# A change to a kernel

A Trainium2 kernel in raw Bass. Each change is traced through the code before it is run; then its result is given, and at the end why.

## The inputs

From the reference program:

~~~python
D_MODEL = 1024
BATCH = 1
SEQ = 512
DEPTH = 1
MEM_LEN = 256
HEAD_DIM = 64
EPS = 1e-6
A_HEADS = 6
A_PATTERNS = ((128, 1), (512, 4), (2048, 16))
N_BUCKETS = 32
REL_MAX_DIST = 2048
B_HEADS = 4
B_KEY_DIM = 64
B_VAL_DIM = 96
B_CHUNK = 64
C_HEADS = 4
N_EXPERTS = 64
TOP_K = 8
N_GROUPS = 8
TOPK_GROUPS = 4
EXPERT_HIDDEN = 256
SHARED_HIDDEN = 256
ROUTED_SCALE = 2.5
MOE_BLOCK = 128
A_WIDTH = A_HEADS * HEAD_DIM
B_QK_WIDTH = B_HEADS * B_KEY_DIM
B_WIDTH = B_HEADS * B_VAL_DIM
C_WIDTH = C_HEADS * HEAD_DIM
N_BRANCHES = 3
IN_SPLITS = (A_WIDTH, A_WIDTH, A_WIDTH, B_QK_WIDTH, B_QK_WIDTH, B_WIDTH, B_WIDTH, C_WIDTH, N_BRANCHES * D_MODEL)
IN_WIDTH = sum(IN_SPLITS)
kernel_name = 'hybrid_dilated_hgrn2_memxattn_moe_block'
_drawn_inputs = setup_inputs
def setup_inputs(seed: int = 0) -> dict:
    key = jax.random.key(seed)
    ks = jax.random.split(key, 24)
    f32 = jnp.float32
    def nrm(k, shape, scale):
        return jax.random.normal(k, shape, f32) * scale
    def gain(k, shape):
        return 1.0 + 0.02 * jax.random.normal(k, shape, f32)
    L = DEPTH
    return {
        'x': nrm(ks[0], (BATCH, SEQ, D_MODEL), 1.0),
        'mem': nrm(ks[1], (BATCH, MEM_LEN, D_MODEL), 1.0),
        'attn_norm_g': gain(ks[2], (L, D_MODEL)),
        'w_in': nrm(ks[3], (L, D_MODEL, IN_WIDTH), D_MODEL ** -0.5),
        'q_norm_a': gain(ks[4], (L, HEAD_DIM)),
        'k_norm_a': gain(ks[5], (L, HEAD_DIM)),
        'rel_bias': nrm(ks[6], (N_BUCKETS, A_HEADS), 0.1),
        'lb_logits': nrm(ks[7], (DEPTH + 1, B_QK_WIDTH), 0.5),
        'out_norm_b': gain(ks[8], (L, B_WIDTH)),
        'mem_norm_g': gain(ks[9], (L, D_MODEL)),
        'w_mem_kv': nrm(ks[10], (L, D_MODEL, 2 * C_WIDTH), D_MODEL ** -0.5),
        'q_norm_c': gain(ks[11], (L, HEAD_DIM)),
        'k_norm_c': gain(ks[12], (L, HEAD_DIM)),
        'w_branch_a': nrm(ks[13], (L, A_WIDTH, D_MODEL), A_WIDTH ** -0.5),
        'w_branch_b': nrm(ks[14], (L, B_WIDTH, D_MODEL), B_WIDTH ** -0.5),
        'w_branch_c': nrm(ks[15], (L, C_WIDTH, D_MODEL), C_WIDTH ** -0.5),
        'w_out': nrm(ks[16], (L, D_MODEL, D_MODEL), D_MODEL ** -0.5),
        'ffn_norm_g': gain(ks[17], (L, D_MODEL)),
        'w_router': nrm(ks[18], (L, D_MODEL, N_EXPERTS), D_MODEL ** -0.5),
        'router_bias': nrm(ks[19], (L, N_EXPERTS), 0.01),
        'w_exp_up': nrm(ks[20], (L, N_EXPERTS, D_MODEL, 2 * EXPERT_HIDDEN), D_MODEL ** -0.5),
        'w_exp_down': nrm(ks[21], (L, N_EXPERTS, EXPERT_HIDDEN, D_MODEL), EXPERT_HIDDEN ** -0.5),
        'w_shared_up': nrm(ks[22], (L, D_MODEL, 2 * SHARED_HIDDEN), D_MODEL ** -0.5),
        'w_shared_down': nrm(ks[23], (L, SHARED_HIDDEN, D_MODEL), SHARED_HIDDEN ** -0.5),
    }
def setup_inputs(seed=0):
    import zlib
    import numpy as np
    out = dict(_drawn_inputs(seed))
    spreads = {}
    factors = {'q_norm_a': 3.409, 'mem_norm_g': 2.954, 'q_norm_c': 3.559}
    for name, (base, spread) in spreads.items():
        noise = np.random.default_rng([zlib.crc32(name.encode()), seed]).standard_normal(out[name].shape)
        drawn = base * np.exp(spread * noise) if base else spread * noise
        out[name] = __import__('jax').numpy.asarray(drawn.astype(out[name].dtype))
    for name, factor in factors.items():
        out[name] = (out[name] * factor).astype(out[name].dtype)
    return out
~~~

## The kernel

This version passes the check below. Parts that the changes do not touch are left out, as marked.

~~~python
from contextlib import ExitStack
import numpy as np
import concourse.bass as bass
from concourse import mybir
F32 = mybir.dt.float32
F32R = mybir.dt.float32r
I32 = mybir.dt.int32
U32 = mybir.dt.uint32
ALU = mybir.AluOpType
ACT = mybir.ActivationFunctionType
AX = mybir.AxisListType
P = 128
D, T, M = 1024, 512, 256
KD, NT, NM = D // P, T // P, M // P
HD = 64
AW, BK, BV, CW = 6 * HD, 4 * HD, 4 * 96, 4 * HD
# ... lines 17 to 19 left out
E, FH = 64, 256
# ... lines 21 to 26 left out
UNITS = 2 * NT
EARLY = 3 * KD - (A_PAIRS + C_PAIRS) * UNITS // 2
ROWS = 96
DMA_ENGINES = 16
SHARE = ROWS // DMA_ENGINES
# ... lines 32 to 38 stand in the diff
SETS = E // PER
TO_INT = 12582912.0
def shape_constants():
    i = np.arange(P)
    r, c = i[:, None], i[None, :]
# ... lines 44 to 51 left out
    last = np.where(times > 0, np.log(np.maximum(times, 1)), MASKED)
    tokens = np.stack([i + P * t - NO_TOKEN for t in range(NT) for _ in range(SETS)], 1)
    engine, turn, share = np.arange(DMA_ENGINES), np.arange(TURN), np.arange(SHARE)
# ... lines 55 to 64 left out
def ahead(n, last):
    return min(max(BLOCKS * (TURN - n) - LEAD, 0), BLOCKS) if last else BLOCKS
def view(a, *shape):
    names = "abcd"[:len(shape)]
    return a if len(shape) == 1 else a.rearrange(
        f"p ({' '.join(names)}) -> p {' '.join(names)}", **dict(zip(names[1:], shape[1:])))
def bcast(a, *shape):
    return a.broadcast_to(list(shape))
def build(nc, io, out, const, u_dram, table_dram, debug=None):
    ctx = ExitStack()
    with ctx:
        def sem(name):
            return ctx.enter_context(nc.semaphore(name))
        words = 53200
        arena_base = -(-nc.sbuf_base // 32) * 32
        arena = ctx.enter_context(nc.sbuf_tensor("arena", [P, words], F32))
        top = [0]
        def at(offset, *shape):
            return view(arena[:, offset:offset + int(np.prod(shape))], *shape)
# ... lines 84 to 89 left out
        ident, flip, counting, before, ones, level = (square[:, n, :] for n in range(6))
# ... lines 91 to 95 left out
        x_at = take(NT, D)
        x_tok = at(x_at, NT, D)
        hT_at = take(KD, T)
        bias_at = take(6, T)
        bias = at(bias_at, 6, T)
        ring_at = take(3, KD, T)
        gates_at = take(3 * KD, T)
        gates = at(gates_at, 3 * KD, T)
        qa_at, ka_at, va_at = take(NT, AW), take(NT, AW), take(NT, AW)
        qa, ka, va = (at(o, NT, AW) for o in (qa_at, ka_at, va_at))
# ... lines 106 to 129 left out
        rec = gates_at + 4096
# ... lines 131 to 135 left out
        o_gate = at(gates_at + 2048, NT, BV)
        c_sq = at(gates_at, 1536)
        ffn_gain = at(bias_at + 1024, D)
        u_tok = at(gates_at + 4096, NT, D)
# ... lines 140 to 144 left out
        def rounded(name, offset, *shape):
            n = int(np.prod(shape))
            tensor = nc.alloc_sbuf_tensor_at(name, [P, n], F32R, offset=arena_base + 4 * offset)
            return view(tensor[:, 0:n], *shape)
        def rounded_pair(name, offsets, *shape):
            return [rounded(f"{name}_{part}", o, *shape) for part, o in zip(("high", "low"), offsets)]
        hT = rounded_pair("hT", (hT_at, x_at), KD, T)
        memT = rounded_pair("memT", (gates_at, gates_at + 2048), KD, M)
        yT = rounded_pair("yT", (ka_at, hT_at), KD, T)
        mixT_halves = [rounded_pair(f"mixT{h}", (gates_at + 2048 * h, staging_at + 2048 * h), KD // 2, T) for h in range(2)]
        mixT = [[mixT_halves[k // 4][part][:, k % 4, :] for k in range(KD)] for part in range(2)]
        uT = rounded_pair("uT", (hT_at, ka_at), KD, T)
# ... lines 157 to 159 left out
        front_raw = [arena[:, ring_at + 2048 * n:ring_at + 2048 * (n + 1)] for n in range(2)]
        front_split = [rounded(f"front_split{n}", ring_at + 4096 * (n + 1), 2, 2048) for n in range(2)]
        s_up_split = [rounded(f"s_up_split{n}", o, 2, 2048) for n, o in enumerate((gates_at + 8192, gates_at))]
        r_sig = at(ib_at + 2 * 256, T)
        w_high = rounded("w_high", ib_at + 7 * 256, NT, E)
# ... lines 165 to 167 left out
        fold = rounded("fold", logits_at + 2048, SHARE, ROWS)
        deal_more = at(logits_at + 2048 + SHARE * ROWS, TURN * DMA_ENGINES + PER)
        dealt_to = view(deal_more[:, 0:TURN * DMA_ENGINES], TURN, DMA_ENGINES)
        own = deal_more[:, TURN * DMA_ENGINES:TURN * DMA_ENGINES + PER]
        lo_hot = rounded("lo_hot", gates_at + 4096, NT, E, DMA_ENGINES)
        half_words = 2 * SETS * SHARE * 3 * PER
# ... lines 174 to 182 stand in the diff
        hidT = rounded("hidT", logits_at + 2048 + 768, 2, 2, 2 * ROWS)
        hid = at(qa_at, 2, FH)
        e_tanh = at(qa_at + 512, 2, FH)
        e_act = at(qa_at + 1024, 2, FH)
# ... lines 187 to 190 left out
        ps = [ctx.enter_context(nc.psum_tensor(f"bank{n}", [P, 512], F32)) for n in range(8)]
        c_in = [sem(f"const_in{n}") for n in range(12)]
        x_in = [sem(f"x_in{t}") for t in range(NT)]
        mem_in = sem("mem_in")
        front_in = [sem(f"front_in{s}") for s in range(2)]
        front_high, front_low, front_used = map(sem, ("front_high", "front_low", "front_used"))
        f_done, f_high, f_low, gains_done, gains_out = map(sem, ("f_done", "f_high", "f_low", "gains_done", "gains_out"))
        table_out, hankel_in = sem("table_out"), sem("hankel_in")
        x_squared, x_rooted, x_normed, mem_normed = map(sem, ("x_squared", "x_rooted", "x_normed", "mem_normed"))
        unit_done, unit_out = sem("unit_done"), sem("unit_out")
        v_step = sem("v_step")
        lb_in_exp, lb_exp = sem("lb_in_exp"), sem("lb_exp")
        f_exp, f_ready, q_tanh, log_ready = map(sem, ("f_exp", "f_ready", "q_tanh", "log_ready"))
        diff_ready, expo_ready, kq_ready = map(sem, ("diff_ready", "expo_ready", "kq_ready"))
        level_done, level_taken = sem("level_done"), sem("level_taken")
        inc_done, state_ready = sem("inc_done"), sem("state_ready")
        qk_summed, qk_rooted = sem("qk_summed"), sem("qk_rooted")
        o_summed, o_rooted, og_tanh, c_summed, c_rooted = map(sem, ("o_summed", "o_rooted", "og_tanh", "c_summed", "c_rooted"))
        staged, pair_done, pair_out = map(sem, ("staged", "pair_done", "pair_out"))
        qk_done, max_ready, exp_done, pT_done, pT_out, pv_done, y_done = map(
            sem, ("qk_done", "max_ready", "exp_done", "pT_done", "pT_out", "pv_done", "y_done"))
        gate_done, gate_tanh, gate_out = map(sem, ("gate_done", "gate_tanh", "gate_out"))
        x_again, s_down_in = sem("x_again"), sem("s_down_in")
        yT_done, yT_high, yT_low, mix_done, mix_taken, mixed, mixT_high, mixT_low = map(
            sem, ("yT_done", "yT_high", "yT_low", "mix_done", "mix_taken", "mixed", "mixT_high", "mixT_low"))
        x1_done, x1_ready, x1_squared, x1_rooted, u_ready = map(sem, ("x1_done", "x1_ready", "x1_squared", "x1_rooted", "u_ready"))
        u_stored, uT_done, uT_high, uT_low, router_high, router_low = map(
            sem, ("u_stored", "uT_done", "uT_high", "uT_low", "router_high", "router_low"))
# ... lines 219 to 225 stand in the diff
        gather_in = [sem(f"gather_in{n}") for n in range(2)]
        gT_done, gT_high, gT_low = map(sem, ("gT_done", "gT_high", "gT_low"))
        tanh_done, act_ready, hid_ready, hidT_done, hidT_high, hidT_low = map(
            sem, ("tanh_done", "act_ready", "hid_ready", "hidT_done", "hidT_high", "hidT_low"))
        y_ready, added = map(sem, ("y_ready", "added"))
        groups = [("qf", QB, 512), ("qa", QA, AW), ("ka", KA, AW), ("va", VA, AW), ("ib", IB, BV), ("og", OG, BV),
                  ("kv", None, 2 * CW), ("qc", QC, CW)]
        G0, B0, O0, S0 = 16, 28, 32, 36
# ... lines 234 to 237 left out
        def raw_block(w):
            a, b = block_shape(w)
            return view(front_raw[w % 2][:, 0:a * b], a, b)
        def split_block(w):
            a, b = block_shape(w)
            both = s_up_split[w - S0] if w >= S0 else front_split[w % 2]
            return [view(both[:, part, 0:a * b], a, b) for part in range(2)]
# ... lines 245 to 250 left out
        for kind, k in plan:
            if kind == "group":
                units += [(groups[k][0], t) for t in range(tiles_of.get(groups[k][0], NT))]
            elif kind not in ("level", "increments"):
                units.append((kind, k))
        number = {u: n for n, u in enumerate(units)}
# ... lines 257 to 259 left out
        def one(e):
            return slice(e, e + 1) if isinstance(e, int) else bass.ds(e, 1)
# ... lines 262 to 275 left out
        def _(sp):
# ... lines 277 to 288 left out
            def load_block(w):
                if w >= 2:
                    sp.wait_ge(front_low, w - 1)
# ... lines 292 to 295 left out
                elif w < B0:
                    src = w_in[:, :, GATES + 256 * (w - G0):GATES + 256 * (w - G0 + 1)]
                elif w < O0:
                    src = w_branch[:, :, 256 * (w - B0):256 * (w - B0 + 1)]
                elif w < S0:
                    half, k0 = (w - O0) // 2, 4 * (w % 2)
                    src = w_out[:, k0:k0 + 4, half * 512:(half + 1) * 512]
                else:
                    src = w_sup[:, 4 * (w - S0):4 * (w - S0) + 4, :]
# ... lines 305 to 318 left out
            with sp.Fori(0, (B0 - G0) // 2 - 1) as i:
                for q in range(2):
                    sp.wait_ge(front_low, i * 2 + (G0 + q + 1))
# ... lines 322 to 333 left out
            for w in range(O0, S0 + 2):
                load_block(w)
            for t in range(NT):
                sp.wait_ge(u_ready, t + 1)
                sp.dma_start(u_dram[t * P:(t + 1) * P, :], u_tok[:, t, :]).then_inc(u_stored, 16)
            sp.wait_ge(x1_done, 2 * NT)
            sp.dma_start(s_down_w[:, :, :], w_sdn).then_inc(s_down_in, 16)
            up_src = io["w_exp_up"][0].rearrange("e (p j k) n -> p e j (k n)", p=P, j=2)
            dn_src = io["w_exp_down"][0].rearrange("e (p k) n -> p e (k n)", p=P)
            def load_expert(e, n, u0):
# ... lines 344 to 369 stand in the diff
            sp.wait_ge(routed, 1)
            fullest = sp.value_load(most_i[0:1, 0:1], min_val=0, max_val=T)
# ... lines 372 to 378 stand in the diff
        def _(pool):
            pool.memset(eps, EPS).then_inc(c_in[8], 1)
            pool.wait_ge(c_in[8], 1)
            pool.memset(rel[32:33, :], 1.0).then_inc(c_in[8], 1)
            for n, name in enumerate(("q_norm_a", "k_norm_a", "q_norm_c", "k_norm_c")):
                for half in range(2):
                    pool.dma_start(gain_rows[16 + n:17 + n, half * HD:(half + 1) * HD], io[name]).then_inc(c_in[1], 16)
# ... lines 386 to 392 left out
            def wait_pass(semaphore, r, scale, plus):
                if isinstance(r, int):
# ... lines 395 to 406 left out
            def scatter(e, r):
                wait_pass(y_ready, r, E, e + 1)
                if not isinstance(r, int) or e >= 1:
# ... lines 410 to 413 left out
            def expert_pass(r):
                wait_pass(index_ready, r, 1, 1)
                for e in range(3):
                    gather(e, r)
                for e in range(E):
                    if e + 3 < E:
                        gather(e + 3, r)
                    if isinstance(r, int) and e == 0:
                        pool.wait_ge(out_stored, 16 * NT)
                    scatter(e, r)
                wait_pass(added, r, 16 * E, 16 * E)
            pool.wait_ge(u_stored, 16 * NT)
            expert_pass(0)
            pool.reg_mov(turn, 0)
            fullest = pool.value_load(most_i[0:1, 0:1], min_val=0, max_val=T)
            with pool.If(fullest > ROWS):
                with pool.Fori(1, PASSES) as r:
                    with pool.If(fullest > r * ROWS):
                        pool.reg_add(turn, turn, 1)
                        expert_pass(r)
        @block.scalar
        def _(act):
            def copy(o, i, **kw):
                return nc.scalar.activation(o, i, ACT.Copy, **kw)
            def high_block(w):
                if w >= S0:
                    act.wait_ge(*((mixed, KD) if w == S0 else (x1_done, 2 * NT)))
                elif w >= 2:
                    act.wait_ge(*used(w - 2))
                act.wait_ge(front_in[w % 2], 16 * (w // 2 + 1))
                copy(split_block(w)[0], raw_block(w)).then_inc(front_high, 1)
# ... lines 445 to 453 left out
            copy(gains[:, 0:24], ps[3][:, 0:24]).then_inc(gains_out, 1)
            high_block(0)
            act.wait_ge(gains_out, 1)
            def feature_major(f):
                act.wait_ge(f_done, f + 1)
                dst, src = (hT[0][:, f, :], ps[4 + f % 4][:, :]) if f < KD else (memT[0][:, f - KD, :], ps[4 + f % 4][:, 0:M])
                copy(dst, src, scale=gains[:, f:f + 1]).then_inc(f_high, 1)
# ... lines 461 to 463 left out
            for k in range(2):
                act.wait_ge(unit_done, k + 1)
                copy(table[0:6, k * T:min(SPAN, (k + 1) * T)], ps[k][0:6, 0:min(T, SPAN - k * T)]).then_inc(unit_out, 1)
# ... lines 467 to 469 left out
            for t in range(NM):
                nc.scalar.activation(at(gates_at + t * D, D), mem[:, t, :], ACT.Square,
# ... lines 472 to 475 left out
            def exponents(j):
# ... lines 477 to 484 left out
                elif j == LEVELS:
# ... lines 486 to 500 left out
            def take_unit(kind, k):
# ... lines 502 to 504 left out
                if kind == "qf":
                    ins = copy((qT, fT)[k // 2][:, k % 2, :], bank[:, :])
                elif kind == "bias":
                    ins = copy(bias[:, k, :], bank[:, :])
                elif kind == "kv":
                    ins = copy(kv[:, k, :], bank[:, :])
                elif kind == "kdT":
                    ins = copy(kdT[:, k, :], bank[:, 0:3 * P])
                elif kind == "o":
                    ins = copy(o_tok[:, k, :], bank[:, 0:BV])
                else:
                    dst, width = token_major[kind]
                    ins = copy(dst[:, k, :], bank[:, 0:width])
                ins.then_inc(unit_out, 1)
            for g, (kind, _, _) in enumerate(groups):
# ... lines 520 to 560 left out
            def attention(i, dilated):
# ... lines 562 to 564 left out
                copy(qkT[:, 0, :], ps[0][:, :], scale=gains[:, (16 if dilated else 18):(17 if dilated else 19)]).then_inc(pair_out, 1)
                width = T if dilated else M
                copy(qkT[:, 1, 0:width], ps[1][:, 0:width], scale=gains[:, (17 if dilated else 19):(18 if dilated else 20)]).then_inc(pair_out, 1)
# ... lines 568 to 574 left out
                for j in range(UNITS):
# ... lines 576 to 579 left out
                    copy(probsT[:, j % 2, 0:keys], ps[4][:, 0:keys]).then_inc(pT_out, 1)
                    if j % 2 == 0:
                        gate(j // 2, i * 4 + (pairs * 4 + EARLY + j // 2 + 1))
                    if j in (2, 7):
                        q = j // 7
                        act.wait_ge(front_in[q], i * 16 + 16 * (pairs + (G0 + EARLY // 2 + 2) // 2 + 1))
                        copy(split_block(G0 + q)[0], raw_block(G0 + q)).then_inc(front_high, 1)
            with act.Fori(0, A_PAIRS) as i:
                attention(i, True)
            with act.Fori(0, C_PAIRS) as i:
                attention(i, False)
            for k in range(KD):
                act.wait_ge(yT_done, k + 1)
                copy(yT[0][:, k, :], ps[k % 4][:, :]).then_inc(yT_high, 1)
            act.wait_ge(c_in[10], 16)
            copy(routerT[0], w_router).then_inc(router_high, 1)
            for m in range(KD):
                act.wait_ge(mixed, m + 1)
                copy(mixT[0][m], gates[:, KD + m, :]).then_inc(mixT_high, 1)
                if m % 2:
                    high_block(B0 + m // 2 + 2)
            for w in (O0 + 2, O0 + 3, S0):
# ... lines 602 to 609 left out
            for t in range(NT):
                act.wait_ge(uT_done, t + 1)
                for half in range(2):
                    copy(uT[0][:, 4 * half:4 * half + 4, t * P:(t + 1) * P],
                         view(ps[2 * (t % 2) + half][:, :], 4, P)).then_inc(uT_high, 1)
            high_block(S0 + 1)
            act.wait_ge(r_done, 1)
            nc.scalar.activation(r_sig[0:E, :], ps[4][0:E, :], ACT.Tanh, scale=0.5).then_inc(r_tanh, 1)
            for t in range(NT):
                act.wait_ge(s_up, t + 1)
                nc.scalar.activation(s_hid[:, t, :], ps[t][:, 0:FH], ACT.Tanh, scale=0.5).then_inc(s_tanhed, 1)
            def shared():
                for t in range(NT):
                    act.wait_ge(s_hidT_done, t + 1)
                    if t >= 2:
                        act.wait_ge(s_down, 2 * (t - 1))
                    copy(s_hidT[t % 2], ps[6 - t % 2][:, 0:2 * P]).then_inc(s_hidT_out, 1)
# ... lines 627 to 641 stand in the diff
                    copy(gatheredT[:, n % 2, 0, 4 * half:4 * half + 4, :],
                         view(ps[half][:, 0:4 * ROWS], 4, ROWS)).then_inc(gT_high, 1)
            def gate_tanh_of(n, m, used):
                act.wait_ge(block_used, used)
                nc.scalar.activation(e_tanh[0:ROWS, n % 2, :], ps[2 + 3 * (n % 2)][0:ROWS, 0:FH], ACT.Tanh,
                                     scale=0.5).then_inc(tanh_done, 1)
            def result(n, m, used):
                act.wait_ge(block_used, used)
                if not isinstance(m, int) or m >= 2:
                    act.wait_ge(added, m * 16 - 16)
                copy(y_out[0:ROWS, n % 2, 0:512], ps[4][0:ROWS, :])
                copy(y_out[0:ROWS, n % 2, 512:1024], ps[6][0:ROWS, :]).then_inc(y_ready, 1)
            def expert(n, m, u, round0, start=False, last=False):
                q, blocks = BLOCKS * n + LEAD, ahead(n, last)
                act.wait_ge(hidT_done, m + 1)
                copy(hidT[:, n % 2, 0, :], ps[3][:, 0:2 * ROWS]).then_inc(hidT_high, 1)
                if not start:
                    result(n + 1, m - 1, u + 2)
                for j in range(min(blocks, 2)):
                    high(q + j, u + (LEAD + j), round0)
                if not last or n + 1 < TURN:
                    gate_tanh_of(n + 1, m + 1, u + 4)
                if not last or n + 2 < TURN:
                    high_tokens(n + 2, m + 2)
                if blocks > 2:
                    high(q + 2, u + (LEAD + 2), round0)
            def expert_pass(m0, u0, rounds, between=None, r=0):
                if between:
                    between()
                else:
                    high(0, u0, rounds)
                    act.wait_ge(set_done, r + 1)
                    high(1, u0 + 1, rounds)
                high_tokens(0, m0)
                high(2, u0 + 2, rounds)
                high(3, u0 + 3, rounds)
                gate_tanh_of(0, m0, u0 + 2)
                high_tokens(1, m0 + 1)
                high(4, u0 + 4, rounds)
                for n in range(TURN):
# ... lines 682 to 698 stand in the diff
            steps = [0]
            def then(ins):
                steps[0] += 1
                ins.then_inc(v_step, 1)
                dve.wait_ge(v_step, steps[0])
            def low_block(w):
                dve.wait_ge(front_high, w + 1)
                high_part, low_part = split_block(w)
                v.tensor_tensor(low_part, raw_block(w), high_part.bitcast(F32), ALU.subtract).then_inc(front_low, 1)
            def feature_major(f):
                dve.wait_ge(f_high, f + 1)
                parts, k, width = (hT, f, T) if f < KD else (memT, f - KD, M)
                v.scalar_tensor_tensor(parts[1][:, k, :], ps[4 + f % 4][:, 0:width], gains[:, f:f + 1],
                                       parts[0][:, k, :].bitcast(F32), ALU.mult, ALU.subtract).then_inc(f_low, 1)
# ... lines 713 to 718 left out
            then(v.tensor_tensor(lb[:, 0:2], gains[:, 20:22], lb[:, 4:6], ALU.subtract))
            v.tensor_tensor(lb[:, 2:4], gains[:, 22:24], lb[:, 4:6], ALU.subtract).then_inc(lb_in_exp, 1)
# ... lines 721 to 757 left out
            def differences(j):
# ... lines 759 to 763 left out
                v.tensor_tensor(e_v, b_v, bcast(b_v[:, :, ref:ref + 1], P, n, 2 * m), ALU.subtract).then_inc(diff_ready, 1)
            def products(j):
# ... lines 766 to 768 left out
                elif j == LEVELS + 1:
# ... lines 770 to 778 left out
            def take_level(j):
# ... lines 780 to 782 left out
                for c in range(NT):
                    dve.wait_ge(level_done, 4 * j + c + 1)
                    src = view(ps[4 + c][:, :], 4, P)
# ... lines 786 to 797 left out
            q_sq, k_sq = view(c_sq[:, 0:1024], NT, CW), view(c_sq[:, 1024:1536], NM, CW)
# ... lines 799 to 856 left out
            def stage(i, dilated):
# ... lines 858 to 860 left out
                for which, (src, root) in enumerate(zip((q_src, k_src), roots)):
# ... lines 862 to 881 left out
            def attention(i, dilated, base, following):
# ... lines 883 to 890 left out
                def low_gates(q):
                    dve.wait_ge(front_high, i * 2 + (pairs * 2 + G0 + EARLY // 2 + 2 + q + 1))
                    high_part, low_part = split_block(G0 + q)
                    v.tensor_tensor(low_part, raw_block(G0 + q), high_part.bitcast(F32), ALU.subtract).then_inc(front_low, 1)
# ... lines 895 to 925 left out
            with dve.Fori(0, A_PAIRS - 1) as i:
# ... lines 927 to 933 left out
            for k in range(KD):
                dve.wait_ge(yT_high, k + 1)
                v.tensor_tensor(yT[1][:, k, :], ps[k % 4][:, :], yT[0][:, k, :].bitcast(F32), ALU.subtract).then_inc(yT_low, 1)
            dve.wait_ge(router_high, 1)
            v.tensor_tensor(routerT[1], w_router, routerT[0].bitcast(F32), ALU.subtract).then_inc(router_low, 1)
            def low_mixed(m):
                dve.wait_ge(mixT_high, m + 1)
                v.tensor_tensor(mixT[1][m], gates[:, KD + m, :], mixT[0][m].bitcast(F32), ALU.subtract).then_inc(mixT_low, 1)
# ... lines 942 to 955 left out
            def residual(half, t):
                dve.wait_ge(x1_done, NT * half + t + 1)
                x_v = x_tok[:, t, half * 512:(half + 1) * 512]
                v.tensor_tensor(x_v, x_v, ps[NT * half + t][:, :], ALU.add).then_inc(x1_ready, 1)
# ... lines 960 to 970 left out
            low_block(S0)
            dve.wait_ge(c_in[11], 16)
            for t in range(NT):
                residual(1, t)
                if t > 0:
                    second_norm(t - 1)
            second_norm(NT - 1)
# ... lines 978 to 985 stand in the diff
                dve.wait_ge(s_tanhed, t + 1)
                then(v.scalar_tensor_tensor(s_hid[:, t, :], s_hid[:, t, :], 1.0, ps[t][:, 0:FH], ALU.add, ALU.mult))
                v.scalar_tensor_tensor(s_hid[:, t, :], s_hid[:, t, :], 0.5, ps[t][:, FH:2 * FH], ALU.mult,
                                       ALU.mult).then_inc(s_hidden, 1)
            def shared():
                def take_down(t):
                    for half in range(2):
                        dve.wait_ge(s_down, 2 * t + half + 1)
                        x_v = x_tok[:, t, half * 512:(half + 1) * 512]
                        ins = v.tensor_tensor(x_v, x_v, ps[(2 * t + half) % 4][:, :], ALU.add)
                        if half:
# ... lines 997 to 1001 left out
                low(0, 0)
                read_deal(0)
                take_down(1)
                low(1, 1)
# ... lines 1006 to 1008 left out
            v.tensor_copy(fold, view(deal_in[:, 0:SHARE * ROWS], SHARE, ROWS))
            v.tensor_copy(deal_more, deal_in[:, SHARE * ROWS:SHARE * ROWS + TURN * DMA_ENGINES + PER])
            dve.wait_ge(r_turned, 1)
            r_ps = view(ps[5][:, 0:NT * E], NT, E)
            then(v.tensor_scalar(score, r_ps, 0.5, 0.5, ALU.mult, ALU.add))
            then(v.tensor_tensor(choice, score, bcast(router_bias[:, None, :], P, NT, E), ALU.add))
            best = view(rs[:, 0:256], NT * GROUPS, 8)
# ... lines 1016 to 1019 left out
            group_score = view(rs[:, 256:288], NT, GROUPS)
            then(v.tensor_tensor(rs[:, 256:288], best[:, :, 0:1].rearrange("p n a -> p (n a)"),
                                 best[:, :, 1:2].rearrange("p n a -> p (n a)"), ALU.add))
            group_top, group_at = view(rs[:, 288:320], NT, 8), view(rs[:, 320:352], NT, 8)
# ... lines 1024 to 1029 left out
            group_f = view(rs[:, 352:384], NT, 8)
            then(v.tensor_copy(rs[:, 352:384], rs[:, 320:352].bitcast(U32)))
            group_hit = view(rs[:, 384:512], NT, GROUPS, TOP_GROUPS)
# ... lines 1033 to 1036 left out
            group_mask = view(rs[:, 512:544], NT, GROUPS)
# ... lines 1038 to 1042 left out
            top8 = view(rs[:, 576:608], NT, 8)
# ... lines 1044 to 1059 left out
            then(v.tensor_tensor(w_low, weight, w_high.bitcast(F32), ALU.subtract))
            dve.wait_ge(place_done, 1)
            p_v = view(ps[4][:, 256:256 + NT * E], NT, E)
# ... lines 1063 to 1088 left out
            def own_parts(r):
                dve.wait_ge(set_done, r + 1)
                for g, sets in ((0, 3), (3, 3), (6, 2)):
                    bank, c0 = set_bank(g)
                    src = view(bank[:, c0:c0 + sets * 144], sets, SHARE * 3, PER)
# ... lines 1094 to 1096 left out
            def read_deal(r):
                dve.wait_ge(folded, r + 1)
                if not isinstance(r, int):
                    dve.wait_ge(added, r * (16 * E))
                v.tensor_reduce(slot_w[0:ROWS, :], ps[7][0:ROWS, E:3 * E].rearrange("p (v e) -> p e v", v=2), AX.X, ALU.add)
# ... lines 1102 to 1109 stand in the diff
                    parts = gatheredT[:, n % 2, :, 4 * half:4 * half + 4, :]
                    v.tensor_tensor(parts[:, 1], view(ps[half][:, 0:4 * ROWS], 4, ROWS), parts[:, 0].bitcast(F32),
                                    ALU.subtract).then_inc(gT_low, 1)
            def hidden(n, m, e):
                bank = ps[2 + 3 * (n % 2)]
# ... lines 1115 to 1122 left out
            def expert(n, m, e, u, last=False):
                q, blocks = BLOCKS * n + LEAD, ahead(n, last)
                dve.wait_ge(hidT_high, m + 1)
                parts = hidT[:, n % 2, :, :]
                v.tensor_tensor(parts[:, 1], ps[3][:, 0:2 * ROWS], parts[:, 0].bitcast(F32), ALU.subtract).then_inc(hidT_low, 1)
                if blocks > 0:
                    low(q, u + LEAD)
                if blocks > 1:
                    low(q + 1, u + (LEAD + 1))
                if not last or n + 1 < TURN:
                    hidden(n + 1, m + 1, e + 1)
                if not last or n + 2 < TURN:
                    low_tokens(n + 2, m + 2)
                if blocks > 2:
                    low(q + 2, u + (LEAD + 2))
            def expert_pass(m0, u0, r=0):
                if isinstance(r, int):
                    split_place(0, -1.0)
                    dve.wait_ge(u_stored, 16 * NT)
                    dve.wait_ge(uT_done, NT)
                    engine_hot(0)
                    engine_hot(1)
                    shared_hidden(0)
                    shared_hidden(1)
                    engine_hot(2)
                    engine_hot(3)
                    shared_hidden(2)
                    share_hot(0)
                    shared_hidden(3)
                    share_hot(1)
                    shared()
                else:
                    split_place(r, -float(ROWS))
                    dve.wait_ge(block_used, r * (BLOCKS * E))
                    for t in range(NT):
                        engine_hot(t)
                    share_hot(0)
                    share_hot(1)
                    own_parts(r)
                    read_deal(r)
                    low(0, u0)
                    low(1, u0 + 1)
                low_tokens(0, m0)
                low(2, u0 + 2)
                low(3, u0 + 3)
                hidden(0, m0, 0)
                low_tokens(1, m0 + 1)
                low(4, u0 + 4)
                for n in range(TURN):
                    expert(n, m0 + n, n, u0 + BLOCKS * n)
                with dve.Fori(1, E // TURN - 1) as g:
                    for n in range(TURN):
                        expert(n, m0 + (g * TURN + n), g * TURN + n, u0 + (g * (BLOCKS * TURN) + BLOCKS * n))
                last = E - TURN
                for n in range(TURN):
                    expert(n, m0 + (last + n), last + n, u0 + BLOCKS * (last + n), True)
            expert_pass(0, 0)
            fullest = dve.value_load(most_i[0:1, 0:1], min_val=0, max_val=T)
            with dve.If(fullest > ROWS):
                with dve.Fori(1, PASSES) as r:
                    with dve.If(fullest > r * ROWS):
                        expert_pass(r * E, r * (BLOCKS * E), r)
        @block.tensor
        def _(pe):
            mm = nc.tensor.matmul
            tr = nc.tensor.transpose
            def products(bank, left, right, first, last):
                for q, (a, b) in enumerate(((0, 0), (1, 0), (0, 1))):
# ... lines 1191 to 1199 left out
            def group(g, n):
                name, _, width = groups[g]
                tiles = tiles_of.get(name, NT)
                for kh in range(2):
                    pe.wait_ge(front_low, 2 * g + kh + 1)
                    weights = split_block(2 * g + kh)
                    for t in range(tiles):
                        bank = ps[(n + t) % 4]
                        if kh == 0:
                            if n + t >= 4:
                                pe.wait_ge(unit_out, n + t - 3)
                            elif n + t == 3:
                                pe.wait_ge(gains_out, 1)
                        for kk in range(4):
                            k = 4 * kh + kk
                            if g == 0:
                                left, right = [w[:, kk, t * P:(t + 1) * P] for w in weights], [part[:, k, :] for part in hT]
                            else:
                                left = [part[:, k, t * P:(t + 1) * P] for part in (memT if name == "kv" else hT)]
                                right = [w[:, kk, :] for w in weights]
# ... lines 1220 to 1302 left out
            def gate(h, part, which, blocks):
                if part == 0:
                    if h % 2 == 0:
                        pe.wait_ge(front_low, blocks)
# ... lines 1307 to 1379 left out
            for m in range(KD):
                if m % 2 == 0:
                    pe.wait_ge(front_low, B0 + m // 2 + 1)
                weights = split_block(B0 + m // 2)
                for br, (first, blocks) in enumerate(((0, 3), (3, 3), (6, 2))):
# ... lines 1385 to 1389 left out
                    for kk in range(first, first + blocks):
                        last = products(ps[4 + n % 4][:, :], [w[:, kk, (m % 2) * P:(m % 2 + 1) * P] for w in weights],
                                        [part[:, kk, :] for part in yT], kk == first, kk == first + blocks - 1)
                    last.then_inc(mix_done, 1)
            for half in range(2):
                if half == 1:
                    pe.wait_ge(mix_taken, 3 * KD)
                for kh in range(2):
                    w = O0 + 2 * half + kh
                    pe.wait_ge(front_low, w + 1)
                    if half == 0:
                        pe.wait_ge(mixT_low, 4 * kh + 4)
                    weights = split_block(w)
                    for t in range(NT):
                        for kk in range(4):
                            k = 4 * kh + kk
                            last = products(ps[NT * half + t][:, :], [part[k][:, t * P:(t + 1) * P] for part in mixT],
                                            [w[:, kk, :] for w in weights], k == 0, k == KD - 1)
# ... lines 1408 to 1422 left out
            for kk in range(KD):
                last = products(ps[4][0:E, :], [w[:, kk, :] for w in routerT], [part[:, kk, :] for part in uT], kk == 0, kk == KD - 1)
# ... lines 1425 to 1429 left out
            pe.wait_ge(front_low, S0 + 2)
            def shared_up(t):
                for kk in range(KD):
                    last = products(ps[t][:, :], [part[:, kk, t * P:(t + 1) * P] for part in uT],
                                    [w[:, kk % 4, :] for w in split_block(S0 + kk // 4)], kk == 0, kk == KD - 1)
                last.then_inc(s_up, 1)
# ... lines 1436 to 1446 left out
            def shared():
                def turn_hidden(t):
# ... lines 1449 to 1451 left out
                    elif t >= 2:
# ... lines 1453 to 1458 left out
                for t in range(NT):
# ... lines 1460 to 1466 left out
                    for half in range(2):
                        for f in range(2):
                            last = mm(ps[(2 * t + half) % 4][:, :], s_hidT[t % 2][:, f * P:(f + 1) * P],
                                      s_down_w[:, f, half * 512:(half + 1) * 512], start=f == 0, stop=f == 1)
# ... lines 1471 to 1473 left out
                    elif t == 1:
                        deal_fold(0)
                pe.wait_ge(out_ready, NT)
            def deal_sets(r):
                pe.wait_ge(hot_ready, r * 2 + 2)
                if isinstance(r, int):
# ... lines 1480 to 1487 left out
                last.then_inc(set_done, 1)
# ... lines 1489 to 1497 left out
                    last = tr(ps[k // 4][:, (k % 4) * ROWS:(k % 4 + 1) * ROWS], gathered[0:ROWS, n % 2, k * P:(k + 1) * P],
                              ident[0:ROWS, 0:ROWS])
                last.then_inc(gT_done, 1)
            def up(n, m, u):
# ... lines 1502 to 1512 stand in the diff
                for f in range(2):
                    last = tr(ps[3][:, f * ROWS:(f + 1) * ROWS], hid[0:ROWS, n % 2, f * P:(f + 1) * P], ident[0:ROWS, 0:ROWS])
                last.then_inc(hidT_done, 1)
                if not last_turn or n + 1 < TURN:
                    up(n + 1, m + 1, u + BLOCKS)
                if not last_turn or n + 2 < TURN:
                    transpose_tokens(n + 2, m + 2, turn + (n + 2) // 2)
                pe.wait_ge(low_done, u + 3)
# ... lines 1521 to 1531 stand in the diff
                    shared_up(NT - 1)
                    shared()
                else:
                    deal_sets(r)
                    deal_fold(r)
                transpose_tokens(0, m0, pair0)
                up(0, m0, u0)
                transpose_tokens(1, m0 + 1, pair0)
                for n in range(TURN):
                    expert(n, m0 + n, u0 + BLOCKS * n, pair0)
                with pe.Fori(1, E // TURN - 1) as g:
                    for n in range(TURN):
                        expert(n, m0 + (g * TURN + n), u0 + (g * (BLOCKS * TURN) + BLOCKS * n), pair0 + g * (TURN // 2))
                last = E - TURN
                for n in range(TURN):
                    expert(n, m0 + (last + n), u0 + BLOCKS * (last + n), pair0 + last // 2, True)
            expert_pass(0, 0, 0)
            fullest = pe.value_load(most_i[0:1, 0:1], min_val=0, max_val=T)
            with pe.If(fullest > ROWS):
                with pe.Fori(1, PASSES) as r:
                    with pe.If(fullest > r * ROWS):
                        expert_pass(r * E, r * (BLOCKS * E), r * (E // 2), r)
# ... lines 1554 to 1575 left out
~~~

## The check

Each version is built for the chip and then run in the instruction-level simulator with its race detector on. The run must end, and the outputs must be finite and agree with the reference within bounds. A version can fail by a data race, a semaphore race, a deadlock, NaN or inf, wrong values, a read of memory that it has not written, or a refusal by the build. The simulator fills memory that was never written with NaN and refuses most reads of bytes that still belong to an earlier tile. The race detector takes semaphore waits and drains, with what follows from them, as order. Queue order serves between TensorE's matmuls and transposes, except in the row-tile case below; on another engine it does not order a compute instruction's write after an earlier compute instruction's read, whatever the distance. It also counts as data races, when nothing orders them, two engines on one PSUM bank and 32-partition quadrant, reads included; two matmuls from different row tiles of one tiling mode into one bank and quadrant; and two Pool instructions in which different Q7 cores both read or both write the same 16 partitions, the cores being counted from each operand's start partition. A wait on an engine's compute instruction covers its earlier compute instructions. Most reads of SBUF or PSUM bytes last written under another tensor's name are refused, padding included.

## Change 1, to the kernel above

~~~diff
--- before.py
+++ after.py
@@ -32,7 +32,7 @@
 PASSES = -(-T // ROWS)
 TURN = 4
 BLOCKS = 3
-RAW, SPLIT = 6, 6
+SLOTS, HIGHS = 12, 6
 LEAD = 5
 NO_TOKEN = 4096.0
 PER = P // DMA_ENGINES
@@ -174,9 +174,11 @@
         hi_hot = [rounded(f"hi_hot{h}", o, 2 * SETS, SHARE * 3, PER)
                   for h, o in enumerate((bias_at, staging_at + 2 * D - half_words))]
         own_part = rounded("own_part", ib_at, SHARE, 3, E)
-        raw = [at(ring_at + 2048 * n, 4, 512) for n in (2, 3, 4, 5, 0, 1)]
-        split = [rounded(f"split{n}", o, 2, 4, 512) for n, o in
-                 enumerate((gates_at, gates_at + 4096, gates_at + 8192, hT_at, ka_at, x_at))]
+        slot_at = [ring_at + 2048 * n for n in (2, 3, 4, 5, 0, 1)] + [gates_at + 2048 * n for n in (0, 1, 4, 5)] + [x_at, x_at + 2048]
+        raw = [at(o, 4, 512) for o in slot_at]
+        low_part = [rounded(f"low{n}", o, 4, 512) for n, o in enumerate(slot_at)]
+        high_part = [rounded(f"high{n}", o, 4, 512) for n, o in
+                     enumerate((ka_at, ka_at + 2048, hT_at, hT_at + 2048, gates_at + 4096, gates_at + 6144))]
         gathered = at(staging_at, 2, D)
         y_out = at(logits_at, 2, D)
         gatheredT = rounded("gatheredT", bias_at, 2, 2, KD, ROWS)
@@ -219,7 +221,7 @@
         r_done, r_tanh, r_turned, picked_ready, place_done, routed = map(sem, ("r_done", "r_tanh", "r_turned", "picked_ready", "place_done", "routed"))
         s_up, s_tanhed, s_hidden, s_hidT_done, s_hidT_out, s_down, out_ready, out_stored = map(
             sem, ("s_up", "s_tanhed", "s_hidden", "s_hidT_done", "s_hidT_out", "s_down", "out_ready", "out_stored"))
-        raw_in = [sem(f"raw_in{s}") for s in range(RAW)]
+        raw_in = [sem(f"raw_in{s}") for s in range(SLOTS)]
         high_done, low_done, block_used = sem("high_done"), sem("low_done"), sem("block_used")
         place_split, hot_ready, set_done, own_ready, folded, index_ready = map(
             sem, ("place_split", "hot_ready", "set_done", "own_ready", "folded", "index_ready"))
@@ -344,26 +346,32 @@
                 for j in range(BLOCKS):
                     load_expert_block(e, n, j, u0)
             def load_expert_block(e, n, j, u0):
-                s = (BLOCKS * n + j) % RAW
-                if not isinstance(u0, int) or u0 + j >= RAW:
-                    sp.wait_ge(low_done, u0 + (j - RAW + 1))
+                s = (BLOCKS * n + j) % SLOTS
+                if not isinstance(e, int):
+                    sp.wait_ge(block_used, u0 + (j - SLOTS + (2 if j == 2 else n == 0)))
+                elif not isinstance(u0, int):
+                    sp.wait_ge(block_used, u0 - BLOCKS * n)
                 elif s < 4:
                     sp.wait_ge(x1_done, 2 * NT)
+                elif s < 6:
+                    sp.wait_ge(front_low, S0 + s - 3)
+                elif s < 10:
+                    sp.wait_ge(s_up, NT)
                 else:
-                    sp.wait_ge(front_low, S0 + s - 3)
+                    sp.wait_ge(out_stored, 16 * NT)
                 if j < 2:
                     sp.dma_start(raw[s].rearrange("p k n -> p (k n)"), up_src[:, e, j, :]).then_inc(raw_in[s], 16)
                 else:
                     sp.dma_start(raw[s].rearrange("p k n -> p (k n)"), dn_src[:, e, :]).then_inc(raw_in[s], 16)
             load_expert(0, 0, 0)
             load_expert(1, 1, 3)
-            load_expert_block(2, 2, 0, 6)
-            load_expert_block(2, 2, 1, 6)
+            load_expert(2, 2, 6)
+            load_expert_block(3, 3, 0, 9)
             for t in range(NT):
                 sp.wait_ge(out_ready, t + 1)
                 sp.dma_start(out[0, t * P:(t + 1) * P, :], x_tok[:, t, :]).then_inc(out_stored, 16)
-            load_expert_block(2, 2, 2, 6)
-            load_expert(3, 3, 9)
+            load_expert_block(3, 3, 1, 9)
+            load_expert_block(3, 3, 2, 9)
             with sp.Fori(1, E // TURN) as g:
                 for n in range(TURN):
                     load_expert(g * TURN + n, n, g * (BLOCKS * TURN) + BLOCKS * n)
@@ -372,7 +380,9 @@
             with sp.If(fullest > ROWS):
                 with sp.Fori(1, PASSES) as r:
                     with sp.If(fullest > r * ROWS):
-                        with sp.Fori(0, E // TURN) as g:
+                        for n in range(TURN):
+                            load_expert(n, n, r * (BLOCKS * E) + BLOCKS * n)
+                        with sp.Fori(1, E // TURN) as g:
                             for n in range(TURN):
                                 load_expert(g * TURN + n, n, r * (BLOCKS * E) + (g * (BLOCKS * TURN) + BLOCKS * n))
         @block.gpsimd
@@ -627,15 +637,12 @@
                     if t == 0:
                         high(0, 0, 0)
                     elif t == 2:
-                        act.wait_ge(set_done, 1)
                         high(1, 1, 0)
             def high(q, u, round0):
-                if isinstance(u, int) and u < SPLIT:
-                    free = ((s_up, NT), (u_stored, 16 * NT), (s_up, NT), (s_up, NT), (s_up, NT),
-                            (out_stored, 16 * NT))[u]
-                    act.wait_ge(*free)
-                act.wait_ge(raw_in[q % RAW], round0 * 16 + 16 * (q // RAW + 1))
-                copy(split[q % SPLIT][:, 0], raw[q % RAW]).then_inc(high_done, 1)
+                if isinstance(u, int) and u < HIGHS:
+                    act.wait_ge(*((s_up, NT) if u < 4 else (set_done, 1)))
+                act.wait_ge(raw_in[q % SLOTS], round0 * 16 + 16 * (q // SLOTS + 1))
+                copy(high_part[q % HIGHS], raw[q % SLOTS]).then_inc(high_done, 1)
             def high_tokens(n, m):
                 act.wait_ge(gT_done, m + 1)
                 for half in range(2):
@@ -682,17 +689,17 @@
                     expert(n, m0 + n, u0 + BLOCKS * n, rounds, start=n == 0)
                 with act.Fori(1, E // TURN - 1) as g:
                     for n in range(TURN):
-                        expert(n, m0 + (g * TURN + n), u0 + (g * (BLOCKS * TURN) + BLOCKS * n), rounds + g * 2)
+                        expert(n, m0 + (g * TURN + n), u0 + (g * (BLOCKS * TURN) + BLOCKS * n), rounds + g)
                 last = E - TURN
                 for n in range(TURN):
-                    expert(n, m0 + (last + n), u0 + BLOCKS * (last + n), rounds + last // 2, last=True)
+                    expert(n, m0 + (last + n), u0 + BLOCKS * (last + n), rounds + last // TURN, last=True)
                 result(TURN - 1, m0 + (E - 1), u0 + BLOCKS * E)
             expert_pass(0, 0, 0, shared)
             fullest = act.value_load(most_i[0:1, 0:1], min_val=0, max_val=T)
             with act.If(fullest > ROWS):
                 with act.Fori(1, PASSES) as r:
                     with act.If(fullest > r * ROWS):
-                        expert_pass(r * E, r * (BLOCKS * E), r * (E // 2), r=r)
+                        expert_pass(r * E, r * (BLOCKS * E), r * (E // TURN), r=r)
         @block.vector
         def _(dve):
             v = nc.vector
@@ -978,8 +985,8 @@
             for t in range(NT):
                 for half in range(2):
                     dve.wait_ge(uT_high, 2 * t + half + 1)
-                    high_part, low_part = (part[:, 4 * half:4 * half + 4, t * P:(t + 1) * P] for part in uT)
-                    v.tensor_tensor(low_part, view(ps[2 * (t % 2) + half][:, :], 4, P), high_part.bitcast(F32),
+                    high_view, low_view = (part[:, 4 * half:4 * half + 4, t * P:(t + 1) * P] for part in uT)
+                    v.tensor_tensor(low_view, view(ps[2 * (t % 2) + half][:, :], 4, P), high_view.bitcast(F32),
                                     ALU.subtract).then_inc(uT_low, 1)
             low_block(S0 + 1)
             def shared_hidden(t):
@@ -1102,8 +1109,7 @@
                 v.tensor_scalar(index[0:ROWS, :], ps[7][0:ROWS, 0:E], NO_TOKEN, None, ALU.add).then_inc(index_ready, 1)
             def low(q, u):
                 dve.wait_ge(high_done, u + 1)
-                both = split[q % SPLIT]
-                v.tensor_tensor(both[:, 1], raw[q % RAW], both[:, 0].bitcast(F32), ALU.subtract).then_inc(low_done, 1)
+                v.tensor_tensor(low_part[q % SLOTS], raw[q % SLOTS], high_part[q % HIGHS].bitcast(F32), ALU.subtract).then_inc(low_done, 1)
             def low_tokens(n, m):
                 for half in range(2):
                     dve.wait_ge(gT_high, m * 2 + half + 1)
@@ -1502,11 +1508,11 @@
                 pe.wait_ge(gT_low, m * 2 + 2)
                 for j in range(2):
                     pe.wait_ge(low_done, u + (j + 1))
-                    both = split[(BLOCKS * n + j) % SPLIT]
+                    both = [high_part[(BLOCKS * n + j) % HIGHS], low_part[(BLOCKS * n + j) % SLOTS]]
                     for kk in range(4):
                         k = 4 * j + kk
                         last = products(ps[2 + 3 * (n % 2)][0:ROWS, :], [gatheredT[:, n % 2, part, k, :] for part in range(2)],
-                                        [both[:, part, kk, :] for part in range(2)], k == 0, k == KD - 1)
+                                        [part[:, kk, :] for part in both], k == 0, k == KD - 1)
                     last.then_inc(block_used, 1)
             def expert(n, m, u, turn, last_turn=False):
                 pe.wait_ge(hid_ready, m + 1)
@@ -1521,11 +1527,11 @@
                 pe.wait_ge(hidT_low, m + 1)
                 if not isinstance(m, int) or m >= 1:
                     pe.wait_ge(y_ready, m)
-                both = split[(BLOCKS * n + 2) % SPLIT]
+                both = [high_part[(BLOCKS * n + 2) % HIGHS], low_part[(BLOCKS * n + 2) % SLOTS]]
                 for half in range(2):
                     for f in range(2):
                         last = products(ps[4 + 2 * half][0:ROWS, :], [hidT[:, n % 2, part, f * ROWS:(f + 1) * ROWS] for part in range(2)],
-                                        [both[:, part, 2 * f + half, :] for part in range(2)], f == 0, f == 1)
+                                        [part[:, 2 * f + half, :] for part in both], f == 0, f == 1)
                 last.then_inc(block_used, 1)
             def expert_pass(m0, u0, pair0, r=0):
                 if isinstance(r, int):
~~~

### Trace

1. The diff in order.
- Constants: `RAW, SPLIT = 6, 6` becomes `SLOTS, HIGHS = 12, 6`.
- Buffers: the six two-part `split` buffers go. `raw` has 12 slots, `low_part[n]` aliases `raw[n]`, and `high_part` has six homes in `ka`, `hT` and `gates_at + 4096`.
- Semaphores: `raw_in` has 12 entries.
- SP: `load_expert_block` waits on `block_used` in place of `low_done`, with new start-up waits. The load order around the `out` stores changes, and later rounds peel the first four experts.
- ACT: `high` has new start-up waits, slot numbers and a `raw_in` count of `q // SLOTS`. The round terms become `g`, `last // TURN` and `r * (E // TURN)`.
- DVE: two local names change in the uT split. `low` writes `low_part[q % SLOTS]` over the raw bytes.
- PE: `up` and the down product read `high_part[.. % HIGHS]` and `low_part[.. % SLOTS]`.

2. Layout. Slots 0 to 5 are the ring. Slots 6 to 9 are at gates+0, +2048, +8192 and +10240. Slots 10 and 11 are at x+0 and x+2048. Each holds 4*512 = 2048 words. High parts 4 and 5 are gates+4096 and +6144, so no two of these overlap. `gates` has 24*512 = 12288 words and slot 9 ends exactly there. No allocation grows.

3. Start-up loads. Does a slot still hold live data? Slots 6 to 9 overlap `s_up_split` at `gates_at` and `gates_at + 8192`. `shared_up` reads those, and `sp.wait_ge(s_up, NT)` follows its fourth increment. Slots 10 and 11 replace `x_tok`. Loads (3,3,1) and (3,3,2) have s=10 and s=11 and wait `out_stored >= 64`, while the four stores are issued just before them. Closed, with no cycle among these printed lines.

4. High parts at start-up. u=0..3 wait `s_up >= 4`, after the last PE read of uT there. u=4 and 5 wait `set_done >= 1`, which follows the PE reads of `lo_hot` at gates+4096. `high(1)` loses its `set_done` wait but writes ka+2048, outside `lo_hot`. The DMA reads of `u_tok` in the same gates words precede `set_done` through the DVE's `u_stored` wait before `engine_hot`. Closed.

5. Names. The DMA writes arena bytes, ACT and DVE read `raw` under arena, DVE writes `low{n}` and PE reads `low{n}`. The in-place subtract is elementwise over identical ranges. It waits `high_done >= u+1`, so ACT's read of raw has finished. The next DMA rewrites under arena before the next arena read. No name is read stale here.

6. `raw_in` counts. Expert 4 has g=1, n=0. Its lookahead block is q=5, u=17, slot 5, with wait 1*16 + 16*(0+1) = 32, the second load of slot 5. For n=3, q=14 gives slot 2 and 16g + 32: at g=1 block 26 is the third load of slot 2, needing 48, and 48 is demanded. The last turn has base 60//4 = 15. Round r starts at 16r completed loads per slot. Closed.

7. Reuse of a slot after PE. A slot now carries the low part that PE reads, so a load must wait for PE's use of the block 12 earlier. The `block_used` order comes from PE:
- `up` increments once per j, inside the j loop.
- `expert` runs `up(n + 1, ...)` before the down product, which increments once.

From the start:
- `up(0)` gives 1 and 2, for blocks 0 and 1.
- `expert(0)`: `up(1)` gives 3 and 4, for blocks 3 and 4. Then down(0) gives 5, for block 2.
- `expert(1)`: `up(2)` gives 6 and 7, then down(1) gives 8, for block 5.

With base b=3e, down(e) therefore finishes at b+5. ACT agrees: `result(n + 1, m - 1, u + 2)` waits (u-3)+5 = u+2, and `gate_tanh_of(n + 1, m + 1, u + 4)` waits for the second up block.

8. The j=0 and j=1 loads. The first loop trip is g=1, n=0, u0=12. j=0 waits 12+(0-12+1) = 1, and block 0 is used at 1. j=1 waits 2, and block 1 is used at 2. For n=1, u0=15: j=0 waits 3 and block 3 is used at 3; j=1 waits 4 and block 4 is used at 4. These are exact. For n=0 in a later turn the extra one is merely conservative, except that it equals the need for expert 0.

9. The j=2 load. Is the wait enough? `u0 + (j - SLOTS + 2)` with u0=12 is 12+(2-12+2) = 4. The load goes to slot (0+2)%12 = 2, replacing block 2. Block 2 is read by down(0), through `low_part[(BLOCKS * n + 2) % SLOTS] = low_part[2]`, and that use is count 5. Count 4 is the end of `up(1)`, which PE issues before down(0). The wait is short by one. Middle trip g=7, n=2: u0=90, the wait is 82, and the old expert has b=78 and needs 83. Last trip g=15, n=3: u0=189, the wait is 181, the old b=177 and the need is 182. Every j=2 load in the loop is short.

10. Does anything else order that DMA behind down(0)? SP's earlier waits on this path are `out_ready`, `out_stored`, and `block_used` 1 and 2. PE's `shared()` ends with `pe.wait_ge(out_ready, NT)` before the expert products, so `out_stored` says nothing of them. After `up(1)` PE still has `transpose_tokens(2)`, `low_done >= u+3`, `hidT_low` and then down(0). None of these signals reaches SP before its wait of 4 passes. The `raw_in` and `low_done` chain on slot 2 orders only the earlier load and its subtract. The DMA may write slot 2 while PE has yet to read its low part. The Trainium skill's DMA page leaves ordering to semaphore waits by the issuing sequencer, and here the wait names an earlier product. The suspicion becomes a fault.

11. Remaining places. Reuse of high parts: `high` at u+5 replaces block u-1 and follows `result`'s wait of u+2, which is its use. u+6 and u+7 replace blocks u and u+1. The prior turn's gate wait gives u+1 for expert u, or 2 for expert 0, and covers both blocks. In later rounds, peeled loads wait `u0 - BLOCKS * n` = 192r, all uses of the prior round. The high operands are F32R in SBUF, legal for PE.

12. Forecast. No deadlock, space problem or naming fault is visible ahead of the loop. The first reuse of slot 2 puts a DMA write against an unordered TensorE read, on every schedule by the wait counts. If the DMA landed early the values would be wrong too, but the detector should report the unordered pair first.

Verdict before the run: it fails with a data race (chance of passing: 4 in 100).

### Result

The version failed with a data race.

~~~text
RaceCondition: Single-core race (core 0)
WRITE(arena) without proper synchronization with prior op READ(low2_75) which is PE instruction #2500, but this WRITE is only synchronized with PE instructions through #2489. The current op is SDMA packets on HWDGE queue of SP (qSPDynamicHW) engines 0,1,2,3,4,5,6,7,8,9,10,11,12,13,14,15 (#83 on engine 0).
Prior Instruction I-7747 :  PE Matmult out=[dt.float32@bank4_set:[[512, 96], [1, 512]]] in=[dt.float32r@low2_75_set:[[2048, 128], [1, 512]], dt.float32r@hidT_92_set:[[768, 128], [1, 96]]] start_tensor_calc=False stop_tensor_calc=False tile_size=(128, 128) tile_position=(0, 0) 
Current Instruction I-279 :  SP DMACopy out=[dt.float32@arena_set+20712:[[53200, 128], [1, 2048]], R64[SP_bcreg0_lo:SP_bcreg0_hi]] in=[dt.float32@in_w_exp_down_dram_set:R[SP_tmp_277][[2048, 128], [1, 2048]], R64[SP_bcreg0_lo:SP_bcreg0_hi]] queue=qSPDynamicHW mode=Copy oob_is_err=True cce_op=AluOpType.bypass single_packet=False ant_dge_precooked=True  update:S[raw_in2]+=16
~~~

## Trying a fix

Steps 9 and 10 found this. WRITE(arena), updating `raw_in2` from `in_w_exp_down`, is a `j == 2` load; the READ of `low2_75` into `bank4` with `hidT_92` is the down product. PE #2489 falls short of #2500. The repair must demand `u0 - 7`; the constant 2 gives `u0 - 8`.

~~~diff
--- before.py
+++ after.py
@@ -349,5 +349,5 @@
                 s = (BLOCKS * n + j) % SLOTS
                 if not isinstance(e, int):
-                    sp.wait_ge(block_used, u0 + (j - SLOTS + (2 if j == 2 else n == 0)))
+                    sp.wait_ge(block_used, u0 + (j - SLOTS + (3 if j == 2 else n == 0)))
                 elif not isinstance(u0, int):
                     sp.wait_ge(block_used, u0 - BLOCKS * n)
~~~

For `u0` = 12 the wait becomes 5, exactly down(0); for 90 it is 83, for 189 it is 182. The `j` = 0 and 1 waits already cover their uses, in later rounds too. PE reaches down(e) with blocks loaded before expert e+4, so no cycle should arise. The high-part waits and `raw_in` counts also hold. The remaining risk is a left-out line or a second race that the first one hid, which seems small. Chance of passing: 88 in 100.

The patched version passed the check.

The pass confirms that a wait for `u0 - 7` orders the load of a third block behind the old down product; the patched version was not run on a chip. The patch cures the fault with no more order than needed, since that count is the down product's own increment. Slots, in-place low parts and load order stay. It gives up a load's start between those two counts. No other printed wait needs mending.

## Why change 1 failed

A wait orders a DMA behind the increments it counts and what is ordered before them. Nothing later is covered by that wait. PE's last read of a third block is counted one later than the `up` products issued ahead of it. The rule rests on the code's order of increments and on the Trainium skill's DMA page, which places any semaphore wait on the issuing sequencer before dispatch.

Before the change PE read the separate `split` buffers and only ACT and DVE read `raw`, so `low_done` was enough.

A chip could multiply with bytes of the weights of the expert four later. How often it would is not run.

The trace in hindsight. Steps 9 and 10 decided it, and the patched version, which differs only in that wait, passed.

Step 7 is false in one place: "With base b=3e, down(e) therefore finishes at b+5". For expert 63 no `up` follows, so with b = 189 its down product ends at 192, which is b+3, as `result(TURN - 1, m0 + (E - 1), u0 + BLOCKS * E)` requires. The loop loads reuse only slots of experts up to 59, so the finding stands.

Step 10's list of SP's earlier waits leaves out `u_ready`, `x1_done`, `front_low` and `s_up`. Their increments all come before PE's expert products, so they do not order the load behind down(0) either.

Recounted and right: 82 against 83 and 181 against 182 in step 9, and 32 and 48 in step 6.

To carry over. When a buffer starts to hold data that a later engine reads, recount the reuse wait for each kind of block by the order in which that engine increments the semaphore, including products it issues ahead for the next item.
